# A change to a kernel

A Trainium2 kernel in Tile. Each change is traced through the code before it is run; then its result is given, and at the end why.

## The inputs

From the reference program:

~~~python
D_MODEL = 2048
BATCH = 1
SEQ = 256
DEPTH = 1
HEAD_DIM = 128
MLA_HEADS = D_MODEL // (2 * HEAD_DIM)
MOBA_HEADS = D_MODEL // (2 * HEAD_DIM)
MLA_NOPE = 128
MLA_ROPE = 64
MLA_V = 128
KV_RANK = 512
MOBA_BLOCK = 256
MOBA_TOPK = 3
Q_CHUNK = 128
MOBA_Q_CHUNK = 64
PLE_DIM = 256
ROPE_THETA = 10000.0
EPS = 1e-6
NEG = -1e30
D_FF = -(-8 * D_MODEL // (3 * 256)) * 256
MLA_Q_COLS = MLA_HEADS * (MLA_NOPE + MLA_ROPE)
MOBA_W = MOBA_HEADS * HEAD_DIM
MLA_OUT = MLA_HEADS * MLA_V
MIX_WIDTH = MLA_OUT + MOBA_W
IN_COLS = MLA_Q_COLS + KV_RANK + MLA_ROPE + 3 * MOBA_W
kernel_name = "hybrid_mla_moba_parallel_heads"
_drawn_inputs = setup_inputs
def setup_inputs(seed: int = 0) -> dict:
    key = jax.random.key(seed)
    ks = jax.random.split(key, 20)
    f32 = jnp.float32
    def w(k, shape, fan_in):
        return jax.random.normal(k, shape, f32) * (fan_in ** -0.5)
    def gain(k, shape):
        return 1.0 + 0.02 * jax.random.normal(k, shape, f32)
    x = jax.random.normal(ks[0], (BATCH, SEQ, D_MODEL), f32)
    p = jax.random.normal(ks[1], (DEPTH, BATCH, SEQ, PLE_DIM), f32)
    positions = jnp.broadcast_to(jnp.arange(SEQ, dtype=jnp.int32)[None, :], (BATCH, SEQ))
    return {
        "x": x,
        "p": p,
        "positions": positions,
        "attn_norm": gain(ks[2], (DEPTH, D_MODEL)),
        "w_in": w(ks[3], (DEPTH, D_MODEL, IN_COLS), D_MODEL),
        "kv_norm": gain(ks[4], (DEPTH, KV_RANK)),
        "w_ukv": w(ks[5], (DEPTH, KV_RANK, MLA_HEADS * (MLA_NOPE + MLA_V)), KV_RANK),
        "w_o": w(ks[6], (DEPTH, MIX_WIDTH, D_MODEL), MIX_WIDTH),
        "ffn_norm": gain(ks[7], (DEPTH, D_MODEL)),
        "w_gate": w(ks[8], (DEPTH, D_MODEL, D_FF), D_MODEL),
        "w_up": w(ks[9], (DEPTH, D_MODEL, D_FF), D_MODEL),
        "w_down": w(ks[10], (DEPTH, D_FF, D_MODEL), D_FF),
        "ple_norm": gain(ks[11], (DEPTH, D_MODEL)),
        "w_ple_gate": w(ks[12], (DEPTH, D_MODEL, D_MODEL), D_MODEL),
        "w_ple_proj": w(ks[13], (DEPTH, PLE_DIM, D_MODEL), PLE_DIM),
        "final_norm": gain(ks[14], (D_MODEL,)),
    }
def setup_inputs(seed=0):
    import zlib
    import numpy as np
    out = dict(_drawn_inputs(seed))
    spreads = {}
    factors = {'attn_norm': 8.0, 'kv_norm': 8.0, 'ffn_norm': 4.21, 'ple_norm': 8.0, 'final_norm': 2.786}
    for name, (base, spread) in spreads.items():
        noise = np.random.default_rng([zlib.crc32(name.encode()), seed]).standard_normal(out[name].shape)
        drawn = base * np.exp(spread * noise) if base else spread * noise
        out[name] = __import__('jax').numpy.asarray(drawn.astype(out[name].dtype))
    for name, factor in factors.items():
        out[name] = (out[name] * factor).astype(out[name].dtype)
    return out
~~~

## The kernel

This version passes the check below. Parts that the changes do not touch are left out, as marked.

~~~python
from contextlib import ExitStack
from functools import partial
import concourse.bass as bass
import concourse.tile as tile
from concourse import mybir
from concourse._compat import with_exitstack
F32 = mybir.dt.float32
F32R = mybir.dt.float32r
BF = mybir.dt.bfloat16
I32 = mybir.dt.int32
AF = mybir.ActivationFunctionType
ALU = mybir.AluOpType
AX = mybir.AxisListType
PSUM = bass.MemoryType.PSUM
SEQ, D = 256, 2048
NT = SEQ // 128
# ... lines 17 to 30 left out
def kernel_body(ctx, tc, x, p, positions, attn_norm, w_in, kv_norm, w_ukv, w_o, ffn_norm,
# ... lines 32 to 36 left out
    wpool = ctx.enter_context(tc.tile_pool(name="wpool", bufs=3))
    big = ctx.enter_context(tc.tile_pool(name="big", bufs=1))
    work = ctx.enter_context(tc.tile_pool(name="work", bufs=2))
    small = ctx.enter_context(tc.tile_pool(name="small", bufs=2))
    dram = ctx.enter_context(tc.tile_pool(name="dram", bufs=1, space=bass.MemoryType.DRAM))
# ... lines 42 to 51 left out
    aT = [big.tile([128, KD, SEQ], F32R, name=f"aT{i}") for i in range(2)]
    xt = big.tile([128, NT, D], F32, name="x", tag="xh")
# ... lines 54 to 56 left out
    jp = big.tile([128, 128], I32, name="jp", tag="vb")
    nc.gpsimd.iota(jp, pattern=[[1, 128]], base=0, channel_multiplier=-1)
    tabs = big.tile([128, 768], F32, name="tabs", tag="tabs")
    cos, sin = (tabs[:, i:i + 128].rearrange("q (t f) -> q t f", t=NT) for i in (0, 128))
    kpeT, inv, growa, growb = tabs[:, 256:512], tabs[:, 512:576], tabs[0:16, 640:768], tabs[0:36, 640:768]
    mask = big.tile([128, 384], F32, name="mask", tag="mask")
# ... lines 63 to 87 left out
    def warm_up(n):
        wb = obank()
        for _ in range(n):
# ... lines 91 to 94 left out
    def split_psum(hi, lo, ps, scale=None):
        if scale is None:
            nc.scalar.copy(hi, ps)
            nc.vector.tensor_tensor(lo, ps, hi.bitcast(F32), op=ALU.subtract)
        else:
            nc.scalar.mul(hi, ps, scale)
            nc.vector.scalar_tensor_tensor(lo, ps, scale, hi.bitcast(F32), op0=ALU.mult, op1=ALU.subtract)
    def act_transpose(src, k0, g0, dst, kd0=None, scaled=False, sums=None):
        kd0 = k0 if kd0 is None else kd0
        part = src[:, :, k0 * 128:k0 * 128 + 256]
        if scaled:
            part = S["nrm"][:, (k0 // 2) % 2]
        b = obank()
        for i in range(2):
            for t in range(NT):
                nc.tensor.transpose(b[:, (2 * i + t) * 128:(2 * i + t + 1) * 128],
                                    part[:, t, i * 128:(i + 1) * 128], ident)
        if sums is None:
            both = [(dst[0][:, kd0 + i, :], dst[1][:, kd0 + i, :], b[:, i * 256:(i + 1) * 256],
                     gain[:, g0 + k0 + i:g0 + k0 + i + 1]) for i in range(2)]
            for hi, _, ps, g in both:
                nc.scalar.mul(hi, ps, g)
            for hi, lo, ps, g in both:
                nc.vector.scalar_tensor_tensor(lo, ps, g, hi.bitcast(F32), op0=ALU.mult, op1=ALU.subtract)
            return
        whole, some = S["nrm"][:, 2], S["nrm"][:, 3]
        for i in range(2):
            nc.scalar.mul(whole[:, i], b[:, i * 256:(i + 1) * 256], gain[:, g0 + k0 + i:g0 + k0 + i + 1])
        split_psum(dst[0][:, kd0:kd0 + 2, :], dst[1][:, kd0:kd0 + 2, :], whole)
        a11, a21, a12, a22 = (whole[:, i, t * 128:(t + 1) * 128] for i in range(2) for t in range(2))
        four = some.rearrange("q a (b c) -> q (a b) c", b=2)
        tt = nc.vector.tensor_tensor
        tt(four[:, 0], a21, a22, op=ALU.add)
        tt(four[:, 2], a21, a11, op=ALU.subtract)
        tt(four[:, 1], four[:, 0], a11, op=ALU.subtract)
        tt(four[:, 3], a12, four[:, 1], op=ALU.subtract)
        split_psum(sums[0], sums[1], four)
    def square_sum(src, acc):
        junk = work.tile([128, 512], BF, name="junk", tag="junk")
        nc.scalar.activation(junk[:, :src.shape[-1]], src, AF.Square, accum_out=acc)
    def make_rstd(ss, n, name):
        nt = ss.shape[1]
        v = small.tile([128, nt], F32, name="rs_v", tag="rs_v")
        nc.vector.tensor_reduce(v, ss, axis=AX.X, op=ALU.add)
        nc.vector.tensor_scalar(v, v, 1.0 / n, EPS, op0=ALU.mult, op1=ALU.add)
        s = small.tile([128, nt], F32, name="rs_s", tag="rs_s")
        nc.scalar.activation(s, v, AF.Sqrt)
        y = small.tile([128, nt], F32, name="rs_y", tag="rs_y")
        nc.vector.reciprocal(y, s)
        e = small.tile([128, nt], F32, name="rs_e", tag="rs_e")
        nc.vector.tensor_tensor(e, y, y, op=ALU.mult)
        nc.vector.tensor_tensor(e, e, v, op=ALU.mult)
        nc.vector.tensor_scalar(e, e, -0.5, 1.5, op0=ALU.mult, op1=ALU.add)
        r = const.tile([128, nt], F32, name=name)
        nc.vector.tensor_tensor(r, y, e, op=ALU.mult)
        return r
    units = []
# ... lines 152 to 158 stand in the diff
            u = Unit()
            u.name, u.srcs, u.ks, u.chunks, u.lhs, u.st = name, srcs, pr, chunks, lhs, st
            u.first, u.last, u.evac, u.pool = i == 0, i == len(pairs) - 1, evac, pool
            u.order = order or [(c, t) for c in range(len(chunks)) for t in range(NT)]
# ... lines 163 to 168 stand in the diff
    raws = [wpool.tile([128, 2048], F32, name=f"raw{i}", tag=f"raw{i}", bufs=1) for i in range(3)]
    ring = [wpool.tile([128, RING * 512], F32R, name=f"ring{p}", tag=f"ring{p}", bufs=1) for p in "hl"]
    more = []
    asking = [-1]
    def load(i):
        if i >= len(units) or units[i].again or i in raw:
# ... lines 175 to 184 stand in the diff
            k0 = u.ks[0]
            nc.sync.dma_start(r[:, :, o:o + c1 - c0],
                              w[k0 * 128:(k0 + nk) * 128, c0:c1].rearrange("(k q) c -> q k c", q=128))
            o += c1 - c0
        raw[i] = r
    class Job:
        pass
    jobs, turns = [], []
    def plan(wide):
        last, at = {}, 0
        def job(i, kind, kks, places):
            nonlocal at
            u, jb = units[i], Job()
            jb.unit, jb.kind, jb.kks, jb.turn, jb.first = i, kind, kks, len(turns), None
            if u.store:
                jb.wait = len(turns) - 3
            else:
                top = (RING + 8 if wide + 14 <= i < back else RING + 4) if u.deep else RING
                while at >= top or any(at < x < at + places for x in (RING, RING + 4)) or at + places > top:
                    at = 0 if at + 1 >= top else at + 1
                jb.first = at
                jb.wait = max(last.get(x, -1) for x in range(at, at + places))
                for x in range(at, at + places):
                    last[x] = len(turns)
# ... lines 209 to 215 stand in the diff
            if u.again:
                continue
            if i == wide:
                at = 12
            if i == wide + 3:
# ... lines 221 to 226 stand in the diff
            elif u.store or u.adding or not u.mixed:
                todo = [[("", tuple(range(nk)), nk * nch)]]
            else:
                todo = [[("", (kk,), nch)] for kk in range(nk)]
                if u.last:
                    todo = [[x for y in todo for x in y]]
            for t in todo:
                u.turns.append([job(i, *x) for x in t])
                turns.append(i)
    def parts_of(jb):
        u = units[jb.unit]
        if not hasattr(jb, "h"):
            c = sum(b - a for _, a, b in u.srcs)
            n = {"": c * len(jb.kks), "21": 512}.get(jb.kind, 1024)
            if jb.first is None:
                hl = [x.rearrange("q k c -> q (k c)") for x in parts_tile("wf", u.store, (len(jb.kks), c))]
            elif jb.first >= RING:
                if not more:
                    more.extend(big.tile([128, 2048], F32R, name=f"more{p}", tag=f"f2{p}") for p in "hl")
                o = (jb.first - RING) * 512
                if o >= 2048 and len(more) == 2:
                    most = big.tile([128, 2, 2048], F32R, name="most", tag="xh")
                    more.extend(most[:, p] for p in range(2))
                hl = [x[:, o % 2048:o % 2048 + n] for x in more[2 * (o // 2048):][:2]]
            else:
                hl = [x[:, jb.first * 512:jb.first * 512 + n] for x in ring]
            jb.h, jb.l = hl
            for j, kk in enumerate(jb.kks if not jb.kind else ()):
                u.parts = getattr(u, "parts", {})
# ... lines 256 to 261 stand in the diff
            return quarters(jb)[:, 0:4:3]
        c0, c1 = {"21": (1024, 1536), "t1 t3": (0, 1024), "t4 t2": (1024, 2048),
                  "": (jb.kks[0] * c, (jb.kks[-1] + 1) * c)}[jb.kind]
        return f[:, c0:c1]
    def quarters(jb):
        return raw[jb.unit].rearrange("q k (a c) -> q (k a) c", a=2)
    def by_row_tile(n, *aps):
        n = max([n] + [x.shape[1] for x in aps if len(x.shape) == 3])
        return [x.rearrange("q (k c) -> q k c", k=n) if len(x.shape) == 2 else x for x in aps]
    def split_hi(jb, c0=0, c1=None, n=1):
        h, l, r = by_row_tile(n, *parts_of(jb), raw_of(jb))
        if units[jb.unit].adding:
            nc.scalar.mul(l, r, -1.0)
            nc.gpsimd.dma_start(l, r, accum_op=ALU.add)
        nc.scalar.copy(h[:, :, c0:c1], r[:, :, c0:c1])
    def split_lo(jb, c0=0, c1=None, n=1):
        if units[jb.unit].adding:
# ... lines 279 to 291 stand in the diff
    def three(b, xs, h, l, start, stop):
        xh, xl = xs
        nc.tensor.matmul(b, xh, h, start=start, stop=False)
        nc.tensor.matmul(b, xl, h, start=False, stop=False)
        nc.tensor.matmul(b, xh, l, start=False, stop=stop)
    def take_banks(u):
        banks = u.st["banks"] = u.st["banks"] or {}
        for j, ct in enumerate(u.order):
            if ct not in banks:
                banks[ct] = B["acc"][(j + u.bank0) % 4] if u.pool is None else obank()
    def begins(u, key):
        new = key not in u.st["begun"]
        u.st["begun"].add(key)
        return new
    def product(u, kks):
        end = u.last and kks[-1] == len(u.ks) - 1
        take_banks(u)
        parts = u.parts if not u.again else units[u.again].parts
        for c, t in u.order:
            c0, c1 = u.chunks[c]
            b = u.st["banks"][c, t][:, 0:c1 - c0]
            for kk in kks:
                h, l = parts[kk]
                three(b, u.lhs(u.ks[kk], t), h[:, c0:c1], l[:, c0:c1], begins(u, (c, t)), end and kk == kks[-1])
            if end:
                if u.mixed and u.into is None and not isinstance(u.evac, partial):
                    us = S["U"][:, t, c0:c1]
                    nc.vector.tensor_tensor(us, us, b, op=ALU.add)
                    u.evac(c, t, c0, c1, us)
                else:
                    u.evac(c, t, c0, c1, b)
        if end and u.mixed:
            B["acc"], B["rot"], B["next"] = u.st["free"], [u.st["banks"][ct] for ct in u.order], 0
        elif end and u.swap:
            swap_banks()
    def seven(u, turn):
        st = u.st
        if turn == 0 and u.sevens_first:
            take_banks(u)
            n = B["next"] % 4
            st["free"] = B["rot"][n:] + B["rot"][:n]
            B["rot"], B["next"] = [st["banks"][1, 1]] if u.first else [], 0
            st.update(zip(("m1", "m7", "m5", "m6"), st["free"]))
        h, l = u.turns[turn][0].h, u.turns[turn][0].l
        k = u.ks[0]
        a11, a12, a22 = u.lhs(k, 0), u.lhs(k + 1, 0), u.lhs(k + 1, 1)
        s1, s2, s3, s4 = (u.sums(k, j) for j in range(4))
# ... lines 339 to 341 left out
        for q, m, xs in todo:
            b = st["banks"][alone[m]] if m in alone else st[m]
            three(b, xs, h[:, 512 * q:512 * q + 512], l[:, 512 * q:512 * q + 512], begins(u, alone.get(m, m)),
                  u.sevens_end and m not in alone)
        if turn == 3 and u.sevens_end:
            U = S["U"] = big.tile([128, NT, 1024], F32, name="U", tag="vb")
            c1, c2 = U[:, :, 0:512], U[:, :, 512:1024]
            tt = nc.vector.tensor_tensor
            nc.scalar.copy(c1[:, 0], st["m1"])
            tt(c2[:, 0], c1[:, 0], st["m6"], op=ALU.add)
            tt(c1[:, 1], c2[:, 0], st["m7"], op=ALU.add)
            tt(c2[:, 0], c2[:, 0], st["m5"], op=ALU.add)
            tt(c2[:, 1], c1[:, 1], st["m5"], op=ALU.add)
            B["rot"], B["next"] = st["free"], 0
            if u.into is not None:
                def join(hs=S["h"][:, :, u.into:u.into + 1024]):
                    tt(hs, hs, U, op=ALU.add)
                    yield 1
                add(join())
    def sums_of(parts, k0, pairs, at, tag="vb"):
        for n, kk in enumerate(pairs):
            both = big.tile([128, 2, 2, SEQ], F32, name="both", tag=tag)
            whole, some = both[:, 0], both[:, 1]
            h, l = (x[:, kk - k0:kk - k0 + 2] for x in parts)
            tt = nc.vector.tensor_tensor
            tt(whole, h.bitcast(F32), l.bitcast(F32), op=ALU.add)
# ... lines 368 to 370 left out
            tt(four[:, 0], a21, a22, op=ALU.add)
            tt(four[:, 1], four[:, 0], a11, op=ALU.subtract)
            tt(four[:, 2], a21, a11, op=ALU.subtract)
            tt(four[:, 3], a12, four[:, 1], op=ALU.subtract)
            split_psum(hi, lo, some)
            yield 1
    def sum_at(pairs, at):
        def f(k, j):
            o = at + 2 * pairs.index(k) + j // 2
            return tuple(aT[i][:, o, j % 2 * 128:j % 2 * 128 + 128] for i in range(2))
        return f
    tasks, posts = [], []
    def add(gen, wait=0, front=False):
        tasks.insert(0 if front else len(tasks), [wait, gen])
    def step():
        for tk in list(tasks):
            if tk[0] > 0:
                tk[0] -= 1
                continue
# ... lines 390 to 396 left out
    def rotary_tables():
# ... lines 398 to 405 left out
        eng.tensor_scalar(n, n, MAGIC, None, op0=ALU.subtract)
        eng.tensor_scalar(nh, n, 1.0 / 2048.0, MAGIC, op0=ALU.mult, op1=ALU.add)
        eng.tensor_scalar(nh, nh, MAGIC, 2048.0, op0=ALU.subtract, op1=ALU.mult)
        eng.tensor_tensor(n, n, nh, op=ALU.subtract)
        import numpy as np
        rest, parts = TWO_PI, []
        for _ in range(3):
            c = float(np.floor(rest / 2.0 ** (np.floor(np.log2(rest)) - 10)) * 2.0 ** (np.floor(np.log2(rest)) - 10))
            parts.append(c)
            rest -= c
        parts.append(float(np.float32(rest)))
# ... lines 417 to 420 left out
        yield 3
# ... lines 422 to 428 left out
    def rope(x1, x2, cs, sn, shape, o1=None, o2=None):
# ... lines 430 to 440 left out
        tt = nc.vector.tensor_tensor
        tt(a, x1, sn, op=ALU.mult)
        tt(b, x2, sn, op=ALU.mult)
        tt(o1, x1, cs, op=ALU.mult)
        tt(o1, o1, b, op=ALU.subtract)
        tt(o2, x2, cs, op=ALU.mult)
        tt(o2, o2, a, op=ALU.add)
    att = big.tile([128, 3072], F32, name="att", tag="att")
    turn = {"P": 0, "pT": 0}
    rb_tile, kp_tile = att[:, 2304:2816], att[:, 2816:3072]
    def attention_tile(kind):
        n = turn[kind]
        turn[kind] += 1
        o = (n % 4) * 384 if kind == "P" else 1536 + (n % 2) * 384
        return att[:, o:o + 384]
    def scores(scale, qT, kT, qpe, pT):
        s = obank()
        for q, c0, nk in ((0, 0, 128), (1, 128, 256)):
# ... lines 459 to 468 left out
        for q, (c0, c1) in enumerate(cols):
            nc.vector.tensor_reduce(nm[:, q:q + 1], P[:, c0:c1], axis=AX.X, op=ALU.max, negate=True)
        for q, (c0, c1) in enumerate(cols):
            nc.scalar.activation(P[:, c0:c1], P[:, c0:c1], AF.Exp, bias=nm[:, q:q + 1],
                                 accum_out=sm[:, q:q + 1])
        yield 1
        ri = small.tile([128, 2], F32, name="ri", tag="ri")
        nc.vector.reciprocal(ri, sm)
        for q, (c0, c1) in enumerate(cols):
            nc.scalar.mul(P[:, c0:c1], P[:, c0:c1], ri[:, q:q + 1])
        yield 2
# ... lines 480 to 488 left out
    def head_mla(half, i):
# ... lines 490 to 492 left out
        def alloc():
            t.append(attention_tile("pT"))
            return t[0]
        yield from scores((NOPE + ROPE) ** -0.5, S["qk"][0][:, hh], S["qk"][1][:, hh],
                          S["qpT"][:, half, i], alloc)
        yield 1
        values(lambda kt: st[:, kt, i * 256 + 128:i * 256 + 256], t[0],
               (S["oM"][0][:, hh, :], S["oM"][1][:, hh, :]))
        S["done"] += 1
    def head_moba(hh):
        def alloc():
            if "pTb" not in S:
                S["pTb"] = big.tile([128, 8, 384], F32, name="pTb", tag="xh")
            return S["pTb"][:, hh]
        yield from scores(DH ** -0.5, S["qk"][0][:, hh], S["qk"][1][:, hh], None, alloc)
        yield 1
        S["doneB"] += 1
    S = {"done": 0, "doneB": 0}
# ... lines 511 to 515 left out
    def prologue():
        for k in range(2, KD, 2):
# ... lines 518 to 523 left out
            if k == 14:
                def rx():
                    S["rx"] = make_rstd(ssx, D, "rx")
                posts.append(rx)
            act_transpose(xt, k, G_ATT, aT)
            yield
    def stage_tile(n):
        return big.tile([128, NT, n], F32, name="stage", tag="stage")
    def cs_b(tab, t, nh, half):
        src = tab[:, t, ::(64 // half)] if half != 64 else tab[:, t, :]
        return src[:, None, :].to_broadcast([128, nh, half])
    def after_ga():
        def g():
            st = S["ga"]
            S["qpT"] = big.tile([128, 2, 4, SEQ], F32, name="qpT", tag="f1l")
            ckt = big.tile([128, 2, 4, SEQ], F32R, name="ckvT", tag="f1h")
            ck = [ckt[:, 0], ckt[:, 1]]
            S["ckvT"] = ck
            for t in range(NT):
                square_sum(st[:, t, 0:512], ssc[:, t, 0:1])
            kp = kp_tile.rearrange("q (t a b) -> q t a b", t=NT, a=2)
            pe = st[:, :, 512:576]
            for i in range(2):
                rope(pe[:, :, 0:32], pe[:, :, 32:64], cos[:, :, ::2], sin[:, :, ::2], [128, NT, 32],
                     kp[:, :, i, 0:32], kp[:, :, i, 32:64])
            yield 1
            S["rc"] = make_rstd(ssc, RANK, "rc")
            act_transpose(st, 0, G_KV, ck)
            act_transpose(st, 2, G_KV, ck)
            yield 1
            b = obank()
            for t in range(NT):
                nc.tensor.transpose(b[:, t * 128:(t + 1) * 128], kp[:, t].rearrange("q a b -> q (a b)"), ident)
            nc.scalar.copy(kpeT, b[:, 0:256])
        add(g())
    def transpose_heads(src, col, n, dst):
        for i0 in range(0, n, 2):
            b = obank()
            for i in range(2):
                for t in range(NT):
                    nc.tensor.transpose(b[:, (2 * i + t) * 128:(2 * i + t + 1) * 128],
                                        src[:, t, col(i0 + i):col(i0 + i) + 128], ident)
            nc.scalar.copy(dst[:, i0:i0 + 2, :], b.rearrange("q (a s) -> q a s", a=2))
            yield 1
    def qk_tile():
        if "qk" not in S:
            S["qk"] = [big.tile([128, 8, SEQ], F32, name=f"qk{i}", tag=f"f2{'hl'[i]}") for i in range(2)]
        return S["qk"]
    def after_q_mla(half):
        def g():
            st = S["q"]
            qk = qk_tile()
            qpT = S["qpT"][:, half]
            qp = qpT[:, 0:2].rearrange("q i s -> q (i s)").rearrange("q (t h r) -> q t h r", t=NT, h=4)
            s4 = st.rearrange("q t (h r) -> q t h r", h=4)
            for t in range(NT):
                rope(s4[:, t, :, 128:160], s4[:, t, :, 160:192], cs_b(cos, t, 4, 32), cs_b(sin, t, 4, 32),
                     [128, 4, 32], qp[:, t, :, 0:32], qp[:, t, :, 32:64])
            yield 1
            yield from transpose_heads(st, lambda i: i * 192, 4, qk[0][:, 4 * half:4 * half + 4])
            b = obank()
            for j in range(2):
                for t in range(NT):
# ... lines 587 to 593 stand in the diff
        def g():
            st = S["kv", half]
            qk = S["qk"]
            yield 1
            yield from transpose_heads(st, lambda i: i * 256, 4, qk[1][:, 4 * half:4 * half + 4])
            yield 1
            for i in range(4):
                add(head_mla(half, i), 0, True)
                yield 1
        add(g())
    def after_qk_moba(half):
        def g():
            st = S["qkb"]
            qk = S["qk"]
            s8 = st.rearrange("q t (h r) -> q t h r", r=128)
            for h0 in (0, 4):
                for t in range(NT):
                    sh = s8[:, t, h0:h0 + 4]
                    rope(sh[:, :, 0:64], sh[:, :, 64:128], cs_b(cos, t, 4, 64), cs_b(sin, t, 4, 64), [128, 4, 64])
                    yield 1
            yield 1
            while S["done"] < 4 + 4 * half:
                yield 1
            q = transpose_heads(st, lambda i: i * 128, 4, qk[0][:, 4 * half:4 * half + 4])
            k = transpose_heads(st, lambda i: 512 + i * 128, 4, qk[1][:, 4 * half:4 * half + 4])
            for _ in zip(q, k):
                yield 1
            while S["done"] < 8:
                yield 1
            for i in range(4):
                add(head_moba(4 * half + i), 0, True)
                if half == 0 or i != 1:
                    yield 1
        add(g())
    def parts_tile(name, slot, shape=(8, SEQ)):
        return [big.tile([128, *shape], F32R, name=name + s, tag=f"{slot}{s}") for s in "hl"]
    def after_v_moba():
        def g():
            S["oB"] = parts_tile("oB", "f1")
            v = S["vb"]
            for hh in range(8):
                while S["doneB"] <= hh:
                    yield 1
                values(lambda kt: v[:, kt, hh * 128:(hh + 1) * 128], S["pTb"][:, hh],
                       (S["oB"][0][:, hh, :], S["oB"][1][:, hh, :]))
                if hh % 2 == 1:
                    yield 1
            S["h"] = big.tile([128, NT, D], F32, name="h", tag="xh")
            for j in range(4):
                if j == 2:
                    yield 1
                load_x(S["h"], j * 512, j * 512 + 512)
        add(g(), 1)
    def simple_evac(key, alloc, rstd, after, nb=4):
# ... lines 648 to 657 left out
    K16 = list(range(KD))
    C2 = [(0, 512), (512, 1024)]
    a_l = lhs_of(aT)
    def kv_alloc(half):
        if "uv" not in S:
            S["uv"] = big.tile([128, 2, NT, 1024], F32, name="uv", tag="xh")
# ... lines 664 to 669 left out
    def ga_evac(c, t, c0, c1, b):
        if "ga" not in S:
            S["ga"] = stage_tile(576)
            S["vb"] = big.tile([128, NT, 1024], F32, name="vb", tag="vb")
# ... lines 674 to 698 left out
    group("q0", [(wi, 0, 1024)], K16, C2, a_l, q0_evac)
    group("u0", [(wu, 0, 1024)], [0, 1, 2, 3], C2, ck_l,
# ... lines 701 to 732 left out
    def add_later(col0, after):
        left = {"n": 4}
        def f(c, t, c0, c1, b):
            if left["n"] == 4:
                S["copied"] = big.tile([128, NT, 1024], F32, name="copied", tag="vb")
# ... lines 738 to 744 left out
    def norm_half(k0, g0, ss=None, name=None, wait=1):
        def after():
            def g():
                for k in range(k0, k0 + 8, 2):
                    act_transpose(S["h"], k, g0, aT)
                    if k == k0 and ss is not None:
                        S[name] = make_rstd(ss, D, name)
                    if k % 4 == 2:
                        yield 1
            add(g(), wait)
        return after
    SEVENS = 7
    def ffn_norm_half(k0):
        def after():
            def g():
                if k0 == 0:
                    S["nrm"] = stage_tile(1024).rearrange("q t (a b) -> q (t a) b", a=2).rearrange(
                        "q n (u v) -> q n u v", u=2)
                    sums = [big.tile([128, 2, 3, 4, 128], F32R, name=f"sums{x}", tag=x) for x in ("att", "more_sums")]
                    last = [big.tile([128, 4, 128], F32R, name="sums6h", tag="tabs"),
# ... lines 765 to 767 left out
                    yield 1
# ... lines 769 to 771 left out
                scale(k0)
                if k0:
                    scale(k0 + 2)
                yield 1
                for k in range(k0, k0 + 8, 2):
                    sums = [S["sums"][i][k // 2] for i in range(2)] if k // 2 < SEVENS else None
                    act_transpose(S["h"], k, G_FFN, aT, scaled=True, sums=sums)
                    nx = k + (4 if k0 else 2)
                    if nx < k0 + 8:
                        scale(nx)
                    if k == 14:
                        rf = make_rstd(ssh, D, "rf0")
                        S["rf"] = const.tile([128, NT], F32, name="rf")
                        nc.vector.reciprocal(S["rf"], S["rs"])
                        nc.vector.tensor_tensor(S["rf"], S["rf"], rf, op=ALU.mult)
                    yield 1
                if k0:
                    S["hd"] = dram.tile([128, NT, D], F32, name="hd")
                    yield 2
                    for n in range(4):
                        nc.sync.dma_start(S["hd"][:, :, n * 512:n * 512 + 512], S["h"][:, :, n * 512:n * 512 + 512])
                        yield 1
            add(g(), 1 if k0 == 0 else 0)
        return after
    def a_sums(k, j):
        return tuple(S["sums"][i][k // 2][:, j] for i in range(2))
    group("wo0", [(wo, 0, 1024)], K16, C2, o_l, add_evac(0, ssh, ffn_norm_half(0)))
    group("wo1", [(wo, 1024, 2048)], K16, C2, o_l, add_evac(1024, ssh, ffn_norm_half(8)), swap=True, deep=True)
    ffT = {}
    def gate_evac(c, t, c0, c1, b):
        if "ff" not in S:
            S["ff"] = stage_tile(1024)
        nc.scalar.activation(S["ff"][:, t, c0:c1], b, AF.Silu, scale=S["rf"][:, t:t + 1])
    def gate_add(ci, c, t, c0, c1, b):
        if "ff" not in S:
            S["ff"] = stage_tile(1024)
        nc.scalar.copy(S["ff"][:, t, c0:c1], b)
        if (c, t) == (1, 1):
            nc.gpsimd.dma_start(S["ff"], S["U"], accum_op=ALU.add)
            def silu():
                for i in range(NT):
                    nc.scalar.activation(S["ff"][:, i], S["ff"][:, i], AF.Silu, scale=S["rf"][:, i:i + 1])
                yield 1
            add(silu(), 4)
    def up_evac(ci, n, nb):
        left = {"n": nb}
        def f(c, t, c0, c1, b, off=0):
            st = S["ff"][:, t, c0 - off:c1 - off]
            nc.vector.scalar_tensor_tensor(st, b, S["rf"][:, t:t + 1], st, op0=ALU.mult, op1=ALU.mult)
# ... lines 821 to 830 stand in the diff
            ft = big.tile([128, 2, 6, SEQ], F32R, name="ffT", tag="att")
            tl = ffT[ci] = [ft[:, 0], ft[:, 1]]
        else:
            tl = ffT[ci] = parts_tile("ffT", "f0")
        for k in range(0, n // 128, 2):
            b = obank()
            for i in range(2):
                for t in range(NT):
                    nc.tensor.transpose(b[:, (2 * i + t) * 128:(2 * i + t + 1) * 128],
                                        st[:, t, (k + i) * 128:(k + i + 1) * 128], ident)
            split_psum(tl[0][:, k:k + 2, :], tl[1][:, k:k + 2, :], b.rearrange("q (a s) -> q a s", a=2))
            if k % 4 == 2:
                yield 1
    def ff_l(k, t):
        ci, kk = divmod(k, 8)
# ... lines 846 to 857 stand in the diff
    def up(ci):
        group(f"u{ci}", [(wup, ci * 1024, ci * 1024 + 1024)], evac=up_evac(ci, 1024, 4), **mixed(f"u{ci}"))
    def gate_up(ci):
        c0 = ci * 1024
        ue = up_evac(ci, 512, 2)
        def both(c, t, a0, a1, b):
            if c == 0:
                gate_evac(c, t, a0, a1, b)
            else:
                ue(c, t, a0, a1, b, 512)
        group(f"gu{ci}", [(wg, c0, DFF), (wup, c0, DFF)], evac=both,
              **mixed(f"gu{ci}"))
    def down(k0, k1, name, ss=None, after=(None, None), halves=(0, 1)):
        for hc in halves:
            group(f"{name}{hc}", [(wd, hc * 1024, hc * 1024 + 1024)], list(range(k0, k1)), C2, ff_l,
                  (add_evac(hc * 1024, ss, after[hc]) if ss is not None else add_later(hc * 1024, after[hc])), swap=True, deep=True,
                  adding={0: (), 1: (3,)}[hc] if name != "dl" else ())
    for ci in range(5):
        gate(ci)
        if ci:
            down(8 * ci - 8, 8 * ci, f"d{ci}", halves=(0,))
        up(ci)
        if ci:
            down(8 * ci - 8, 8 * ci, f"d{ci}", after=(None, lambda: S.__setitem__("mid", S.pop("turned"))), halves=(1,))
    gate_up(5)
    def h_back():
        S["h"] = big.tile([128, NT, D], F32, name="h", tag="xh")
        nc.gpsimd.dma_start(S["h"], S["hd"])
    LAST = ('16 17 18 19 20 21', '16 S18 S19 17 20 21')
    LAST_SUMS = (36, 38)
    for hc in range(2):
        pairs = LAST[hc].split()
        group(f"dl{hc}", [(wd, hc * 1024, hc * 1024 + 1024)], [2 * int(x.strip("S")) + i for x in pairs for i in range(2)],
              C2, ff_l, add_evac(hc * 1024, ssp, norm_half(8 * hc, G_PLE, ssp if hc else None, "rp", 1 if hc else 6)),
              sevens=tuple(i for i, x in enumerate(pairs) if x[0] == "S"), sums=sum_at(LAST_SUMS, 8),
              order=[(0, 0), (1, 0), (0, 1), (1, 1)] if hc else None, deep=True, into=hc * 1024, swap=not hc)
    def p_l(k, t):
        return lhs_of([ffT[5][0][:, 4:6], ffT[5][1][:, 4:6]])(k, t)
    p_v = p[0, 0].rearrange("(t q) e -> q t e", q=128)
    def p_load():
        st = work.tile([128, NT, PLE], F32, name="ra", tag="ra", bufs=1)
        nc.sync.dma_start(st, p_v)
        yield 3
        b = obank()
        for i in range(2):
            for t in range(NT):
# ... lines 904 to 906 left out
    def fg_load():
        S["fg"] = big.tile([128, D], F32, name="fg", tag="vb")
# ... lines 909 to 928 left out
    def pg_evac(base):
        def f(c, t, c0, c1, b):
# ... lines 931 to 934 left out
            def later():
                h_stats(t, col, 512, col // 512)
                yield 2
                times_gain(t, col)
            add(later(), 1)
            if base == 0 and (c, t) == (1, 1):
                S.pop("sg")
        return f
    def pg_half(c, t, c0, c1, b):
        h, col = S["h"], 1536 + c0
        st, hs = S["sg"][:, t, 512 + c0:512 + c1], h[:, t, col:col + 256]
        tt = nc.vector.tensor_tensor
# ... lines 947 to 954 left out
        tt(st, st, PE_B[1536, t][:, c0:c1], op=ALU.mult)
        tt(hs, hs, st, op=ALU.add)
# ... lines 957 to 961 left out
        if c == 0:
            S["v1"] = w
            tt(st, hs, S["fg"][:, col:col + 256], op=ALU.mult)
# ... lines 965 to 967 left out
        tt(st, hs, S["fg"][:, col:col + 256], op=ALU.mult)
# ... lines 969 to 1008 left out
    out_v = out.rearrange("b (t q) d -> q (b t) d", q=128)
    for base, n in ((0, 1024), (1024, 512)):
        group(f"pg{base}", [(wpg, base, base + n)], K16, C2[:n // 512], a_l, pg_evac(base), per=2048 // n)
        units_pe = len(units) - (3 if base else 4)
        group(f"pe{base}", [(wpp, base, base + 1024)], [0, 1], C2, p_l, pe_evac(base // 1024), pool="o")
        units.insert(units_pe, units.pop())
    n0 = len(units)
    group("pgf", [(wpg, 1536, 2048)], K16, [(0, 512)], a_l, pg_last, per=4, bank0=2)
    for n in range(3):
        for i in range(4):
            if n:
                u = Unit()
                u.__dict__.update(units[n0 + i].__dict__)
                u.again = n0 + i
                u.chunks = [(0, 256), (256, 512)]
                units.append(u)
            units[n0 + 4 * n + i].order = [((0, 0), (0, 1), (1, 1))[n]]
            units[n0 + 4 * n + i].store = (None, "f2", None, "f0")[i] if not n else None
            units[n0 + 4 * n + i].bank0 = (2, 3, 0)[n]
    wide = next(i for i, u in enumerate(units) if u.name == "g0")
    plan(wide)
    load(0)
    load(1)
    load_x(xt, 256, 512)
    load(2)
    load_small()
    load_x(xt, 512, 768)
    first = []
    for k in range(2):
        b = obank()
        first.append(b)
        for t in range(NT):
            nc.tensor.transpose(b[:, t * 128:(t + 1) * 128], xt[:, t, k * 128:(k + 1) * 128], ident)
    warm_up(4)
    split_psum(aT[0][:, 0, :], aT[1][:, 0, :], first[0][:, 0:256], gain[:, 0:1])
    split_hi(jobs[0], 0, 512)
    split_lo(jobs[0], 0, 512)
    split_psum(aT[0][:, 1, :], aT[1][:, 1, :], first[1][:, 0:256], gain[:, 1:2])
    split_hi(jobs[0], 512, 960)
    split_lo(jobs[0], 512, 960)
    split(jobs[1])
    add(prologue(), 1)
    def high_parts(todo):
        ahead = [jb for jb in todo if not (jb.kind in ("t1 t3", "t4 t2") and any(
            x.unit == jb.unit and x.kind in ("11 22", "21") for x in todo))]
        for jb in ahead:
# ... lines 1055 to 1063 stand in the diff
            h_back()
        if u.name == "dl0" and u.idx == 0:
            add(sums_of(ffT[4], 32, LAST_SUMS, 8), 5)
        if u.name == "dl0" and u.idx == 2:
            add(p_load())
        if u.name == "pg0" and u.idx == 0:
            fg_load()
        if u.name == "wo0" and u.idx < 4:
# ... lines 1072 to 1078 stand in the diff
                nxt += 1
            if "mid" in S and not u.strassen and u.mixed or u.sevens_end and n == 3:
                late = [jb for jb in todo if jb.turn > j]
                todo = [jb for jb in todo if jb.turn <= j]
            ahead = high_parts(todo) if i >= 5 else []
            if i == 2:
                product(u, [0])
            if n % 2 == 0:
                step()
            for jb in todo:
                if i < 3:
                    for c0, c1 in units[jb.unit].chunks:
                        split_hi(jb, c0, c1, len(jb.kks))
                        split_lo(jb, c0, c1, len(jb.kks))
                    continue
                if jb not in ahead:
                    split_hi(jb)
                split_lo(jb)
            while posts:
                posts.pop()()
            if u.strassen:
                seven(u, n)
            elif i == 2:
                product(u, [1])
            else:
                product(u, [kk for jb in u.turns[n] for kk in jb.kks] if u.turns else range(len(u.ks)))
            if "mid" in S and not u.strassen and u.mixed and 2 * u.idx + n >= 0 and len([*S["mid"]]) >= 0:
                S.pop("mid")
            ahead = high_parts(late)
            for jb in late:
# ... lines 1109 to 1117 stand in the diff
def kernel(**inputs):
    import numpy as np
    import concourse.bacc as bacc
    from concourse.bass_utils import run_bass_kernel_spmd
    nc = bacc.Bacc("TRN2", target_bir_lowering=False, num_devices=1, dynamic_dma_scratch_size=4096)
    arrays, args = {}, []
    for name in _INS:
        a = np.ascontiguousarray(inputs[name])
        arrays[f"in_{name}"] = a
        args.append(nc.dram_tensor(f"in_{name}", a.shape, mybir.dt.from_np(a.dtype), kind="ExternalInput").ap())
    inv = (10000.0 ** (-(np.arange(64, dtype=np.float64) * 2.0 / 128.0))).astype(np.float32).reshape(1, 64)
    arrays["in_inv_freq"] = inv
    args.append(nc.dram_tensor("in_inv_freq", inv.shape, mybir.dt.from_np(inv.dtype), kind="ExternalInput").ap())
    o = nc.dram_tensor("out_h", (1, SEQ, D), F32, kind="ExternalOutput").ap()
    with tile.TileContext(nc) as tc:
        kernel_body(tc, *args, o)
    r = run_bass_kernel_spmd(nc, [arrays], core_ids=[0])
    return r.results[0]["out_h"]
~~~

## The check

Each version is built for the chip and then run in the instruction-level simulator with its race detector on. The run must end, and the outputs must be finite and agree with the reference within bounds. A version can fail by a data race, a semaphore race, a deadlock, NaN or inf, wrong values, a read of memory that it has not written, or a refusal by the build. The simulator fills memory that was never written with NaN and refuses most reads of bytes that still belong to an earlier tile. Tile gives a tile its slot at its first write; tiles of one tag take their slots in the order in which the code first writes them, while other ready work may be reordered; a deadlock over slots is found when the kernel is built.

## Change 1, to the kernel above

~~~diff
--- before.py
+++ after.py
@@ -152,7 +152,7 @@
     class Unit:
         pass
     def group(name, srcs, ks, chunks, lhs, evac, pool=None, singles=0, per=2, sums=None, sevens=(), adding=(),
-              order=None, swap=False, bank0=0, deep=False, into=None):
+              order=None, swap=False, bank0=0, deep=False, into=None, early=()):
         pairs = [ks[i:i + 1] for i in range(singles)] + [ks[i:i + per] for i in range(singles, len(ks), per)]
         st = {"banks": None, "begun": set()}
         for i, pr in enumerate(pairs):
@@ -163,6 +163,7 @@
             u.idx, u.store, u.again, u.into = i, None, None, into
             u.strassen, u.sevens_first, u.sevens_end = i in sevens, i in sevens[:1], i in sevens[-1:]
             u.mixed, u.sums, u.swap, u.bank0, u.deep, u.adding = len(sevens) > 0, sums, swap, bank0, deep, i in adding
+            u.early = i in early
             units.append(u)
     raw = {}
     RING = 12
@@ -175,10 +176,19 @@
             return
         u = units[i]
         u.asked = asking[0]
+        while max(u.raw, u.raw2) >= len(raws):
+            n = len(raws)
+            raws.append(big.tile([128, 2048], F32, name=f"raw{n}", tag=f"f1{'hl'[n - 3]}"))
+        if u.early:
+            r = raws[u.raw][:, 0:1536]
+            (w, c0, _), k0 = u.srcs[0], u.ks[0] * 128
+            nc.sync.dma_start(r[:, 0:512], w[k0:k0 + 128, c0:c0 + 512])
+            nc.sync.dma_start(r[:, 512:1536], w[k0 + 128:k0 + 256, c0:c0 + 1024])
+            nc.sync.dma_start(raws[u.raw2], u.early)
+            raw[i] = r.rearrange("q (a c) -> q a c", a=3)
+            return
         n = sum(c1 - c0 for _, c0, c1 in u.srcs)
         nk = len(u.ks)
-        if u.raw >= len(raws):
-            raws.append(big.tile([128, 2048], F32, name=f"raw{u.raw}", tag=f"f1{'hl'[u.raw - 3]}"))
         r = raws[u.raw][:, 0:nk * n].rearrange("q (k c) -> q k c", k=nk)
         o = 0
         for w, c0, c1 in u.srcs:
@@ -209,7 +219,7 @@
                 at += places
             jobs.append(jb)
             return jb
-        order = [0, 1, 2]
+        order, user = [0, 1, 2], {}
         back = next(i for i, u in enumerate(units) if u.name == "dl0")
         for i, u in enumerate(units):
             u.turns = []
@@ -221,6 +231,14 @@
                 order = [3, 4] + order
             u.raw = order.pop(0)
             order.append(u.raw)
+            u.raw2 = -1
+            if u.early:
+                u.raw2 = order.pop(0)
+                order.append(u.raw2)
+            u.behind = max(user.get(x, -1) for x in (u.raw, u.raw2))
+            for x in (u.raw, u.raw2):
+                if x >= 0:
+                    user[x] = i
             nch, nk = len(u.chunks), len(u.ks)
             if u.strassen:
                 todo = [[("11 22", (0,), 2)], [("21", (0,), 1)], [("t1 t3", (0,), 2)], [("t4 t2", (0,), 2)]]
@@ -256,6 +274,9 @@
                 u.parts[kk] = [x[:, j * c:j * c + c] for x in hl]
         return jb.h, jb.l
     def raw_of(jb):
+        if units[jb.unit].early:
+            r, s = raw[jb.unit], raws[units[jb.unit].raw2]
+            return {"11 22": r[:, 0:3:2], "21": r[:, 1], "t1 t3": s[:, 0:1024], "t4 t2": s[:, 1024:2048]}[jb.kind]
         f = raw[jb.unit].rearrange("q k c -> q (k c)")
         c = f.shape[1] // len(units[jb.unit].ks)
         if jb.kind == "11 22":
@@ -279,13 +300,29 @@
             return
         h, l, r = by_row_tile(n, *parts_of(jb), raw_of(jb))
         tt = nc.vector.tensor_tensor
-        f = quarters(jb) if jb.kind == "21" else None
+        f = quarters(jb) if jb.kind == "21" and not units[jb.unit].early else None
         if f is not None:
             tt(f[:, 0:2], f[:, 1:2].to_broadcast([128, 2, 512]), f[:, 0:4:3], op=ALU.subtract)
         tt(l[:, :, c0:c1], r[:, :, c0:c1], h[:, :, c0:c1].bitcast(F32), op=ALU.subtract)
         if f is not None:
             tt(f[:, 3], f[:, 3], f[:, 0], op=ALU.subtract)
             tt(f[:, 2], f[:, 2], f[:, 3], op=ALU.subtract)
+    def early_sums():
+        for u in units:
+            if not u.early:
+                continue
+            f = big.tile([128, 4, 512], F32, name="wsums", tag="more_sums")
+            (w, c0, _), k0 = u.srcs[0], u.ks[0] * 128
+            nc.gpsimd.dma_start(f.rearrange("q (k a) c -> q k (a c)", k=2),
+                                w[k0:k0 + 256, c0:c0 + 1024].rearrange("(k q) c -> q k c", q=128))
+            yield 3
+            tt = nc.vector.tensor_tensor
+            tt(f[:, 0:2], f[:, 1:2].to_broadcast([128, 2, 512]), f[:, 0:4:3], op=ALU.subtract)
+            tt(f[:, 3], f[:, 3], f[:, 0], op=ALU.subtract)
+            tt(f[:, 2], f[:, 2], f[:, 3], op=ALU.subtract)
+            u.early = dram.tile([128, 2048], F32, name=f"wsums{u.name}{u.idx}")
+            nc.gpsimd.dma_start(u.early, f.rearrange("q a c -> q (a c)"))
+            yield 1
     def split(jb):
         split_hi(jb)
         split_lo(jb)
@@ -587,7 +624,7 @@
                     nc.tensor.transpose(b[:, (2 * j + t) * 128:(2 * j + t + 1) * 128],
                                         qp[:, t, 2 * j:2 * j + 2, :].rearrange("q a b -> q (a b)"), ident)
             for i in range(2):
-                nc.gpsimd.memset(qpT[64 - 64 * i:128 - 64 * i, i::2], 0.0)
+                nc.vector.memset(qpT[64 - 64 * i:128 - 64 * i, i::2], 0.0)
                 nc.scalar.copy(qpT[64 * i:64 * i + 64, i::2], b[64 * i:64 * i + 64].rearrange("q (h s) -> q h s", h=2))
         add(g())
     def after_kv(half):
@@ -821,10 +858,10 @@
             left["n"] -= 1
             if left["n"] == 0:
                 turned = ff_transpose(ci, n, S.pop("ff"))
-                if 0 < ci < 5:
-                    S["turned"] = turned
+                if ci < 5:
+                    S["turned" if ci else "mid"] = turned
                 else:
-                    add(turned, 2 if ci else 1)
+                    add(turned, 2)
         return f
     def ff_transpose(ci, n, st):
         if ci == 5:
@@ -846,12 +883,13 @@
         return lhs_of(ffT[ci])(kk, t)
     wg, wup, wd = w_gate[0], w_up[0], w_down[0]
     def mixed(name, order=((0, 0), (1, 0), (0, 1), (1, 1))):
-        pairs = {'g0': '0 1 2 3 4 5 6 7', 'u0': '6 7 S0 S1 2 3 4 5', 'g1': '6 5 S0 S1 S2 S3 S4 7'}.get(
+        pairs = {'g0': '0 1 2 3 4 5 6 7', 'u0': '6 7 S0 S1 2 3 4 5', 'g1': '6 S0 S1 S2 S3 S4 S5 7'}.get(
             name, '6 S0 S1 S2 S3 S4 S5 7' if name[0] == 'g' else 'S0 S1 S2 S3 S4 S5 S6 7').split()
         n = [int(x.strip("S+")) for x in pairs]
         sevens = tuple(i for i, x in enumerate(pairs) if x[0] == "S")
         return dict(ks=[2 * x + i for x in n for i in range(2)], chunks=C2, lhs=a_l, sums=a_sums, sevens=sevens,
-                    adding=tuple(i for i, x in enumerate(pairs) if x[-1] == "+"), order=list(order) if sevens else None,
+                    adding=tuple(i for i, x in enumerate(pairs) if x[-1] == "+"),
+                    early=sevens[-2 if name[0] == "u" else -1:] if name[-1] in "1234" else (), order=list(order) if sevens else None,
                     swap=not sevens, deep=True)
     def gate(ci):
         group(f"g{ci}", [(wg, ci * 1024, ci * 1024 + 1024)], evac=partial(gate_add, ci) if ci else gate_evac, **mixed(f"g{ci}"))
@@ -1055,9 +1093,19 @@
             split_hi(jb)
         return ahead
     nxt, j = 2, 0
+    coming = 3
+    def loads(end):
+        nonlocal coming
+        while coming < end and (units[coming].again or units[coming].behind < (
+                jobs[nxt].unit if nxt < len(jobs) else len(units))):
+            load(coming)
+            coming += 1
     for i, u in enumerate(units):
         asking[0] = i
-        load(i + 3)
+        if i < wide:
+            load(i + 3)
+        if u.name == "q0" and u.idx == 0:
+            add(early_sums())
         if i < 5:
             load_x(xt, 768 + 256 * i, 1024 + 256 * i)
         if u.name == "dl0" and u.idx == 1:
@@ -1072,7 +1120,9 @@
             step()
         for n in range(max(1, len(u.turns))):
             todo, late = [], []
-            while nxt < len(jobs) and jobs[nxt].wait < j and jobs[nxt].unit <= i + (3 if i > 1 else 1) and \
+            while i not in raw and u.turns:
+                loads(i + 1)
+            while nxt < len(jobs) and jobs[nxt].unit in raw and jobs[nxt].wait < j and jobs[nxt].unit <= i + (3 if i > 1 else 1) and \
                     (jobs[nxt].unit <= i + 2 or i >= wide and units[jobs[nxt].unit].asked < i) and \
                     not (u.sevens_end and 0 <= n < 3 and jobs[nxt].unit > i + 1):
                 todo.append(jobs[nxt])
@@ -1109,9 +1159,7 @@
                 if jb not in ahead:
                     split_hi(jb)
                 split_lo(jb)
-            done = jobs[nxt].unit - 1 if nxt < len(jobs) else len(units)
-            for m in range(i + 4, min(done + 6, len(units)) if i >= wide else min(done + 4, wide + 3)):
-                load(m)
+            loads(len(units) if i >= wide else wide + 3)
             j += not u.again
 _INS = ["x", "p", "positions", "attn_norm", "w_in", "kv_norm", "w_ukv", "w_o", "ffn_norm", "w_gate", "w_up",
         "w_down", "ple_norm", "w_ple_gate", "w_ple_proj", "final_norm"]
~~~

### Trace

1. Hunks in order.
   - `group` and `Unit` gain `early`.
   - `load` creates raw3 and raw4 in a while loop (tags f1h, f1l). For an early unit it fills 1536 columns of one raw buffer and all of a second one.
   - `plan` gives `raw2` and `behind`.
   - `raw_of` has a branch for early units, and `split_lo` skips its quarter sums for them.
   - `early_sums` uses tag more_sums and DRAM tiles `wsums…`.
   - A memset moves from gpsimd to vector.
   - The ci = 0 transposes go into `S["mid"]`.
   - g1's pair order changes, and `mixed` passes `early`.
   - `coming`/`loads` replace the old range loop. The job condition gains `in raw`, and `early_sums` is added at q0.

2. Early set. `early=sevens[-2 if name[0] == "u" else -1:] if name[-1] in "1234"`. For g1 to g4, sevens is (1..6), so unit 6. For u1 to u4, sevens is (0..6), so units 5 and 6. That makes 4 + 8 = 12 units. The kv groups, one of them named u0, do not go through `mixed`, and gu5 ends in 5.

3. Layout. `f` is (k a) c: f0 = (k0, low), f1 = (k0, high), f2 = (k1, low), f3 = (k1, high). `load` writes f0 into columns 0:512 and row k1, that is f2 and f3, into 512:1536. As a = 3, `r[:, 0:3:2]` is f0, f3, which equals the old `quarters(jb)[:, 0:4:3]`. `r[:, 1]` is f2, the old 1024:1536. The second buffer holds f1−f0, f1−f3, then f3−(f1−f0) in slot 3 and f2 minus that in slot 2. These are the three subtractions of `split_lo`, in the same order. "t1 t3" takes 0:1024 and "t4 t2" takes 1024:2048, as before. `by_row_tile` gets shapes [128,2,512], [128,512] and [128,1024], which it handled before. The values agree.

4. In-place subtraction with the broadcast f1: the f0 half is computed while f1 is whole, and the f1 half writes each element after reading that same element. The operands are fp32 in SBUF on all 128 partitions. Legal and right.

5. Does `early_sums` finish before the FFN sums take tag more_sums? The body of `step` is left out, but the passing code fixes the pace. `ffn_norm_half(8)` has wait 0 and yields once before k=8, then once per pair. g0 takes one step per unit and reads k=14 in its eighth unit. If `yield 1` skipped a step, k=14 would come at step 9, after its product, and `S["rf"]` would be missing in `gate_evac`. So `yield 1` means the next step and `yield 3` the third one.
   Trips from q0.0 as step 0: unit 0 is written at 0 and read at 3. A middle one, unit 6, is at 24 and 27. The last, unit 11, is at 44 and 47.

6. Steps available. IN_COLS = 1536+512+64+3072 = 5184, less ga's 960 (the split of `jobs[0]` ends at 960), leaves 4224. A raw buffer holds 2048 columns, so at least 4224·16/2048 = 33 units follow, plus at least 4 for w_ukv: 37. Then wo0 has 8 units. The norm task has wait 1 and first runs at step 46 or later, and its first `act_transpose` with `sums` comes two steps after that, at 48. The line after `if u.name == "wo0" and u.idx < 4:` is `step()`, which adds up to four more. The last wsums access at 47 precedes the first write of sums. The margin is small but positive. The group lines are partly left out; 37 is a lower bound by capacity.

7. Is `u.early` still `True` when a load wants a tile? The first early load is g1's unit 6, beyond g0 and u0, and loads are capped at wide+3 until i reaches wide. All twelve DRAM tiles are assigned by step 47. Before wide, 37+16 units have passed. The store is a gpsimd DMA and the load a sync DMA on a DRAM tile, so Tile orders them by semaphore. Names such as wsumsu15 and wsumsu16 differ, and a tile without a tag is keyed by name, as the two aT tiles show. So no DRAM tag is shared.

8. Raw buffer reuse. `behind` is the last unit that used either buffer, and `loads` needs `behind < jobs[nxt].unit`, so all of that unit's splits are emitted. With three buffers behind is coming−3, the old done+3 bound. With five and no early unit it is coming−5, the old done+5 bound. u1's units 5 and 6 take four buffers and unit 7 the fifth. The `user` entries cover both numbers, and −1 is skipped.

9. Can `while i not in raw and u.turns` spin? At unit i all jobs of lower units are emitted, so jobs[nxt].unit ≥ i. Every coming ≤ i has behind < coming ≤ i, so it advances. Repeat (`again`) units have no `behind`, but `.again or` short-circuits, and their turns are empty. Jobs of turn j have wait < j, so the added `in raw` does not withhold a needed part.

10. Raw3 and raw4 in f1: the first load with them is unit wide+3, emitted once i ≥ wide, after all wo1 products that read oB. The while loop creates 3 before 4. Each is 8192 bytes, as before.

11. `S["mid"]` for ci = 0. u0's last unit is pair 5, plain and mixed. `product` calls the evac, which stores the generator; the following test sees "mid" in S, not strassen, mixed, and `[*S["mid"]]` runs it at once. By then `B["rot"]` is the four accumulation banks whose evacuations are already emitted, so `obank` has banks. ffT[0] in f0 is written before d10 reads it, and the stage tile's last reads precede g1's new stage tile.

12. g1 now starts its sevens at unit 1, where rot can shrink to one bank. The task that used banks there was the u0 transpose, now finished. Sums S0 to S5 exist, since SEVENS = 7. This is the order g2 already uses.

13. The vector memset writes fp32 zeros on 64 partitions from 64 or 0 of an SBUF tile. VectorE may write it, and the transposes that read qp before it are tracked. The gpsimd DMAs of wsums wait on earlier wsums work and vector subtractions, and nothing in that chain waits on a later gpsimd item.

14. Weighing. No fault follows from the printed lines. The riskiest new access is the last wsums tile in tag more_sums against the FFN sums, closed by the counts of steps 5 and 6 (47 against at least 48). The remaining doubt is the unprinted body of `step` and the truth value of a DRAM tile in `if u.early`. The forecast is a pass.

Verdict before the run: it passes the check (chance of passing: 83 in 100).

### Result

The version passed the check. It also gave the right result on a Trainium2 chip.

## Why change 1 passed

A near version deadlocked:

~~~text
DeadlockException: Deadlock detected!
Tile sumsmore_sums_2618 (needed by I-2838, InstTensorCopy from kernel.py::97) is waiting for a slot of tag 'more_sums' of pool 'big' (bufs=1); all of that tag's slots are held by wsums_2738.
If the tiles on a line above must be live at the same time, raise bufs= for their tag or give some of them another tag.
  line 1180, in kernel: with tile.TileContext(nc) as tc:
~~~

From that version to this one:

~~~diff
--- before.py
+++ after.py
@@ -890,5 +890,5 @@
         return dict(ks=[2 * x + i for x in n for i in range(2)], chunks=C2, lhs=a_l, sums=a_sums, sevens=sevens,
                     adding=tuple(i for i, x in enumerate(pairs) if x[-1] == "+"),
-                    early=sevens[-2:] if name[-1] in "1234" else (), order=list(order) if sevens else None,
+                    early=sevens[-2 if name[0] == "u" else -1:] if name[-1] in "1234" else (), order=list(order) if sevens else None,
                     swap=not sevens, deep=True)
     def gate(ci):
~~~

The code and the message decide this case. Tag `more_sums` has one slot (the message says `bufs=1`). It serves `wsums` before g0 and one of the `sums` tiles of `ffn_norm_half`, and tiles of one tag take their slot in the order of their first writes. A `wsums` tile must therefore finish its last access before the FFN sums first write that tag.

`early_sums` uses about four steps per tile: load, `yield 3`, then subtract and store, `yield 1`. The line `early=sevens[-2 if name[0] == "u" else -1:]` gives 4 + 8 = 12 tiles, the last written at step 44 and stored at step 47. The norm task starts at step 46 at the earliest, and its first `act_transpose` with sums comes no sooner than step 48.

The near version's `sevens[-2:]` gives 16 tiles, which would run to steps 60 and 63. Its message shows `sumsmore_sums_2618`, needed by I-2838, waiting for the slot held by `wsums_2738`. Likely that `wsums` tile was written first but still had its subtractions or store behind the sums' first write in an engine's order.

The DRAM copies are loaded only later, for g1 onward, so no load asks for a tile that has not been stored.

The trace in hindsight. The forecast was right. Steps 5, 6 and 14 decided it, naming the contested tag and counting 12 tiles against the norm task. Recounted: 4224·16/2048 = 33, plus 4 is 37, with the last `wsums` access at 47.

Step 12 is false: "rot can shrink to one bank". In g1 the first seven is now at index 1, where `u.first` is false, so `B["rot"]` becomes empty. Running the u0 transposes through `S["mid"]` beforehand closes that risk.

The bound of 48 is loose: the shape `[128, 2, 3, 4, 128]` and the message's copy into `sumsmore_sums` suggest the tag likely takes pairs 3 to 5, written later.

The result settles the doubts about `if u.early` and `step`. Steps 5, 6 and 12 leaned on left-out lines.

To carry over. When background work borrows a one-slot tag ahead of a later owner, count its tiles times steps per tile and check that the last access comes before the owner's first write.
